# A change to a kernel

A Trainium2 kernel in raw Bass for eight cores. Each change is traced through the code before it is run; then its result is given, and at the end why.

## The inputs

From the reference program:

~~~python
D_MODEL = 4096
BATCH = 4
SEQ = 2048
DEPTH = 1
ATTN_WIDTH = D_MODEL // 2
CONV_WIDTH = D_MODEL - ATTN_WIDTH
MIX_WIDTH = ATTN_WIDTH + CONV_WIDTH
HEAD_DIM = 128
V_HEAD_DIM = 2 * HEAD_DIM
N_DIFF_HEADS = ATTN_WIDTH // V_HEAD_DIM
CONV_GROUP = 128
N_CONV_GROUPS = CONV_WIDTH // CONV_GROUP
CONV_TAPS = 31
ROPE_THETA = 500000.0
ROPE_DIM = HEAD_DIM // 4
D_FF = -(-8 * D_MODEL // (3 * 256)) * 256
Q_BLOCK = 128
Q_COLS = N_DIFF_HEADS * 2 * HEAD_DIM
K_COLS = N_DIFF_HEADS * 2 * HEAD_DIM
V_COLS = N_DIFF_HEADS * V_HEAD_DIM
GLU_COLS = 2 * CONV_WIDTH
N_IN = Q_COLS + K_COLS + V_COLS + GLU_COLS
DEEPNORM_ALPHA = (2 * DEPTH) ** 0.25
DEEPNORM_BETA = (8 * DEPTH) ** -0.25
LN_EPS = 1e-5
MAX_POS_OFFSET = 1024
kernel_name = 'hybrid_diffattn_conformer_deepnorm'
def setup_inputs(seed: int = 0) -> dict:
    key = jax.random.key(seed)
    ks = jax.random.split(key, 24)
    f32 = jnp.float32
    L, D, F = DEPTH, D_MODEL, D_FF
    def nrm(k, shape, scale):
        return jax.random.normal(k, shape, f32) * scale
    x = nrm(ks[0], (BATCH, SEQ, D), 1.0)
    offset = jax.random.randint(ks[1], (BATCH, 1), 0, MAX_POS_OFFSET, dtype=jnp.int32)
    positions = offset + jnp.arange(SEQ, dtype=jnp.int32)[None, :]
    w_in = nrm(ks[2], (L, D, N_IN), D ** -0.5)
    b_glu = nrm(ks[3], (L, GLU_COLS), 0.02)
    conv_w = nrm(ks[4], (L, CONV_TAPS, CONV_WIDTH), CONV_TAPS ** -0.5)
    conv_b = nrm(ks[5], (L, CONV_WIDTH), 0.02)
    conv_ln_g = 1.0 + nrm(ks[6], (L, CONV_WIDTH), 0.02)
    conv_ln_b = nrm(ks[7], (L, CONV_WIDTH), 0.02)
    lam_q1 = nrm(ks[8], (L, HEAD_DIM), 0.1)
    lam_k1 = nrm(ks[9], (L, HEAD_DIM), 0.1)
    lam_q2 = nrm(ks[10], (L, HEAD_DIM), 0.1)
    lam_k2 = nrm(ks[11], (L, HEAD_DIM), 0.1)
    subln_g = 1.0 + nrm(ks[12], (L, V_HEAD_DIM), 0.02)
    w_o = nrm(ks[13], (L, MIX_WIDTH, D), MIX_WIDTH ** -0.5 * DEEPNORM_BETA)
    ln1_g = 1.0 + nrm(ks[14], (L, D), 0.02)
    ln1_b = nrm(ks[15], (L, D), 0.02)
    w_gate = nrm(ks[16], (L, D, F), D ** -0.5)
    w_up = nrm(ks[17], (L, D, F), D ** -0.5)
    w_down = nrm(ks[18], (L, F, D), F ** -0.5 * DEEPNORM_BETA)
    ln2_g = 1.0 + nrm(ks[19], (L, D), 0.02)
    ln2_b = nrm(ks[20], (L, D), 0.02)
    return {'x': x, 'positions': positions, 'w_in': w_in, 'b_glu': b_glu,
            'conv_w': conv_w, 'conv_b': conv_b, 'conv_ln_g': conv_ln_g, 'conv_ln_b': conv_ln_b,
            'lam_q1': lam_q1, 'lam_k1': lam_k1, 'lam_q2': lam_q2, 'lam_k2': lam_k2,
            'subln_g': subln_g, 'w_o': w_o, 'ln1_g': ln1_g, 'ln1_b': ln1_b,
            'w_gate': w_gate, 'w_up': w_up, 'w_down': w_down, 'ln2_g': ln2_g, 'ln2_b': ln2_b}
~~~

## The kernel

This version passes the check below. Parts that the changes do not touch are left out, as marked.

~~~python
import itertools
import math
import numpy as np
import concourse.bass as bass
import concourse.mybir as mybir
from concourse.bass_utils import run_bass_kernel_spmd
F32 = mybir.dt.float32
BF16 = mybir.dt.bfloat16
I32 = mybir.dt.int32
AF = mybir.ActivationFunctionType
ALU = mybir.AluOpType
AX = mybir.AxisListType
D = 4096
S = 2048
# ... lines 15 to 19 left out
NFB = DFF // 128
# ... lines 21 to 26 left out
W_K = 16
# ... lines 28 to 31 left out
W_GT = 112
W_UP = 112 + NFB
# ... lines 34 to 39 left out
WOS = 5
# ... lines 41 to 57 left out
NVST = 4
# ... lines 59 to 64 stand in the diff
        self.sem = sem
# ... lines 66 to 68 left out
    def inc(self, key, step=1):
        self.n += step
        self.now[key] = self.n
        return self.sem, step
    def at(self, key):
        return (self.sem, 1) if self.ref is None else (self.sem, self.ref[key])
# ... lines 75 to 83 left out
def dvt(n):
    return (150.0 + 1.042 * n) * 1e-3
# ... lines 86 to 95 left out
        self.i, self.kind, self.bank, self.n, self.rows, self.nk, self.prev = i, kind, bank, n, rows, nk, prev
        self.km = self.mate = None
# ... lines 98 to 101 left out
        self.slot, self.half, self.w, self.prev = slot, half, w, prev
        self.c0, self.s0, self.n = c0, s0, n
        self.first = None
        self.end = None
class Ring:
    def __init__(self, ids):
        self.ids = list(ids)
        self.i = 0
    def next(self):
        self.i += 1
        return self.ids[(self.i - 1) % len(self.ids)]
# ... lines 113 to 115 left out
    def new(self, name, shape, dt):
        n = int(np.prod(shape[1:])) * (2 if dt == BF16 else 4)
        assert self.cur + n <= self.top, (self.tag, name, self.cur, n, self.top)
        t = self.nc.alloc_sbuf_tensor_at(self.tag + name, list(shape), dt, offset=self.cur)
        self.cur = (self.cur + n + 31) // 32 * 32
        return t
# ... lines 122 to 126 left out
        self.first = i == 0
        self.end = i == len(k.qtiles) - 1
# ... lines 129 to 138 left out
        self.done = [[], [], []]
class Kind:
    def __init__(self, nc, env, kind):
        self.env = env
        self.kind = kind
        self.T = TB if kind else TA
# ... lines 145 to 149 left out
        self.G = self.T // 2
        self.NCH = 1 if self.G <= 512 else 2
        self.CW = self.G // self.NCH
# ... lines 153 to 159 stand in the diff
        kind, T, XN, G, KEYS = self.kind, self.T, self.XN, self.G, self.KEYS
# ... lines 161 to 182 left out
        if kind:
            self.tabs.append((m.new("cosp", [128, XB0], F32), m.new("sinp", [128, XB0], F32)))
            p2 = m.cur
        self.tabs.append((m.new("cos", [128, XN], F32), m.new("sin", [128, XN], F32)))
# ... lines 187 to 194 stand in the diff
        m = Mem(nc, tag + "s", slot0)
# ... lines 196 to 230 left out
        self.FIN = (256, 384, 320) if kind else (288, 448, 352)
# ... lines 232 to 242 left out
        self.MH = [m.new(f"mh{i}", [128, 32, G], BF16) for i in range(2)]
# ... lines 244 to 250 stand in the diff
        self.LTMP = m.new("ltmp", [128, G], F32)
        assert m.cur <= slot0 + 8 * 8192
# ... lines 253 to 258 left out
        self.FACC = [fa, m.new("facc1", [128, 32, self.FIN[1]], F32), fc]
        nt = max(self.FIN)
        self.MEANB = m.new("meanb", [128, T], F32)
        self.FSQC = [m.new(f"fsqc{i}", [128, nt], F32) for i in range(3)]
        self.FSQ = m.new("fsq", [128, nt], F32)
        self.RSTD = m.new("rstd", [128, nt], F32)
# ... lines 265 to 270 left out
    def job(self, kind, ring, n, rows=128, nk=32):
# ... lines 272 to 279 left out
        f.end = j.i
# ... lines 281 to 295 left out
    def vjobs(self, h, tiles, ring, km=None):
        sls = [self.load_slot(W_V + 2 * h + q, self.ringsl) for q in range(2)]
        for x0, g0, rows in tiles:
            j = self.job("v", ring, 256, rows)
            j.slots, j.x0, j.h, j.g0, j.km = [s[0] for s in sls], x0, h, g0, km
            for q in range(2):
                for half in range(2):
                    self.use(j, 16 * q + 8 * half, sls[q][1][half])
            j.vst, j.vst_prev = self.vst_n % NVST, self.vst_job[self.vst_n % NVST]
            self.vst_job[j.vst] = j.i
            self.vst_n += 1
            self.need["v", h].append(j)
            yield j
# ... lines 309 to 322 left out
    def qkjobs(self, name, wbase, o, chunks, tab, scale, ring, part=None):
        todo = list(range(8)) if part is None else [0, 1] if part == 0 else [2 * part, 2 * part + 1]
        if todo[0] == 0:
            s1, s2 = self.load_slot(wbase + 8 * o, self.ringsl), self.load_slot(wbase + 8 * o + 1, self.ringsl)
            for x0, d0, n in chunks:
                j1 = self.wjob("r1", ring, s1, x0, n)
                yield j1
                j2 = self.wjob("r2", ring, s2, x0, n)
                self.rope_pair(j1, j2, name, o, tab, d0, scale)
                yield j2
            todo = todo[2:]
        for i in todo:
            s = self.load_slot(wbase + 8 * o + i, self.ringsl)
            for x0, d0, n in chunks:
                j = self.wjob("s", ring, s, x0, n)
                self.store_job(j, name, o, i, d0, scale)
                yield j
    def glu_jobs(self, g, ring, sl, skip=()):
# ... lines 341 to 344 left out
    def glu_pair(self, g, c0, n, ring, sl, km=None):
        jg = self.wjob("g", ring, sl[1], self.GX + c0, n)
        ja = self.wjob("a", ring, sl[0], self.GX + c0, n)
        jg.km = ja.km = km
# ... lines 349 to 355 left out
        yield ja
# ... lines 357 to 363 stand in the diff
        self.td = max(self.td, self.tp) + (dvt(j.n) if j.kind == "a" else 6 * dvt(j.n))
        self.dve.append(("job", j))
# ... lines 366 to 373 stand in the diff
    def order(self):
        kind, T, XN = self.kind, self.T, self.XN
        self.J, self.pool, self.dve, self.taps = [], [], [], []
# ... lines 377 to 382 left out
        names = [(n, o) for n in ("k", "q", "pk") for o in range(2)] + [(n, h) for n in ("v", "pv") for h in range(8)]
# ... lines 384 to 389 stand in the diff
        self.gchunks = splits(self.CCW - self.GC)
        ringall, ringg, ringp = Ring(range(8)), Ring(range(4)), Ring(range(4, 8))
# ... lines 392 to 394 left out
        for half in range(2):
# ... lines 396 to 404 left out
        self.tp = 105.0
# ... lines 406 to 411 left out
        own_q = [(self.XO + c0, c0, n) for c0, n in splits(T)]
        own_k = [(c0, self.KOFF + c0, n) for c0, n in splits(XN)]
# ... lines 414 to 420 stand in the diff
        def items(todo, tab, kc, vt, pre, ring):
            for it in todo:
                nm, o = it[0], it[1]
                part = it[2] if len(it) > 2 else None
# ... lines 425 to 428 left out
                else:
                    yield from self.vjobs(o, vt, ring)
        rest = items(other, own, own_k, own_v, "", ringp)
# ... lines 432 to 438 stand in the diff
                if j is None:
# ... lines 440 to 446 left out
        while any(j.kind == "r1" and j.mate is None for j in self.J):
            j = next(rest)
            self.ran(j)
# ... lines 450 to 462 stand in the diff
            prev_v = [(128 * i, 128 * i, 128) for i in range(8)]
# ... lines 464 to 487 left out
        for dc in range(32):
# ... lines 489 to 492 left out
            for c in range(self.NCH):
                j = self.job("o", ringp, self.CW, nk=16)
# ... lines 495 to 500 stand in the diff
        self.wo_end = [self.bank_job[b] for b in (0, 1)]
        self.ln_weave()
    def of_bank(self, b, n):
        return next((j for j in self.J[n - 1::-1] if j.bank == b), None)
    def ln_weave(self):
        end = self.n_own if self.kind else self.n_proj
        quanta = [j for j in self.J[self.n_front:end] for _ in range(j.nk // 4)]
        pos = 0
        self.ln_fill = [[0] * 16 for _ in range(3)]
        self.ln_done = [[[] for _ in range(16)] for _ in range(3)]
# ... lines 511 to 519 left out
        G = self.G
# ... lines 521 to 536 left out
        self.td = max(self.td, self.tp) + 8.0
# ... lines 538 to 544 left out
        done = {j.i for p in self.ln_done for g in p for j in g}
        self.ln_rest = len(quanta) - pos if self.kind else 0
        self.ln_left = [j for j in self.J[self.n_front:self.n_att] if j.i not in done] if self.kind else []
    def attention(self):
        kind, T = self.kind, self.T
# ... lines 550 to 598 left out
        self.head_need = [need(h) for h in range(8)]
        first = self.n_att if kind else self.n_front
        quanta = [j for j in self.J[first:] for _ in range(j.nk // 4)]
        if not kind:
            quanta = quanta[self.ln_pos:]
        self.fill_at = first if kind else self.n_front
        done_at = {}
        for i, j in enumerate(quanta):
# ... lines 607 to 617 stand in the diff
        for n, a in enumerate(self.slots):
# ... lines 619 to 645 left out
        done = {j.i: n for n, a in enumerate(self.slots) for p in a.done for j in p}
# ... lines 647 to 649 left out
    def units(self):
        NCH = self.NCH
        pairs = [[i] for i in range(8)] if NCH == 1 else [[2 * i, 2 * i + 1] for i in range(4)]
        self.U, self.U_prev, self.F = {}, {}, {}
        held, pin = [None] * 8, set()
        self.rounds = [list(range(sum(ROUNDS[:r]), sum(ROUNDS[:r + 1]))) for r in range(NPAR + 1)]
        seq = []
        def take(key, groups):
            while set(groups[0]) & pin:
                groups.append(groups.pop(0))
            banks = groups.pop(0)
            groups.append(banks)
            self.U[key] = banks
            self.U_prev[key] = [p for p in {held[b]: None for b in banks} if p is not None]
            for b in banks:
                held[b] = key
            return set(banks)
        ring = Ring(range(WOS))
        for dc in range(32):
# ... lines 669 to 677 left out
        for dc in range(32):
            take(("wo", 1, dc), pairs)
            self.c_slot(("wo", 1, dc), W_O + dc, ring, ("wo", 1, dc))
# ... lines 681 to 695 stand in the diff
                if fb >= FIRST:
                    for q, w in (("g", W_GT), ("u", W_UP)):
# ... lines 698 to 709 left out
            else:
                for fi, fb in enumerate(fbs):
                    self.c_slot(("dn", fb), W_DW + NPAN + fi, ring, ("fn", 2, 31))
# ... lines 713 to 718 stand in the diff
                if f and dc == 5:
                    take(("q2", f - 1), ones)
# ... lines 721 to 728 left out
        for half in range(2):
# ... lines 730 to 734 left out
    def unit(self, key, c):
        return self.BK[self.U[key][c]][:, 0:self.CW]
# ... lines 737 to 739 left out
    def bank(self, key, n):
        return self.BK[self.U[key][0]][:, 0:n]
    def gv(self, ap):
        return ap.rearrange("p (c w) -> p c w", c=self.NCH)
class Sigs:
    def __init__(self, sem):
# ... lines 746 to 750 left out
        def many(name, n):
            return [s(f"{name}{i}") for i in range(n)]
# ... lines 753 to 758 left out
        self.act_ev, self.glu, self.rope, self.tap = s("act_ev"), s("glu"), s("rope"), s("tap")
        self.stg_st = [sem(f"stg_st{y}") for y in range(NSTG)]
        self.vst_st, self.cvs_st = many("vst_st", NVST), many("cvs_st", 2)
# ... lines 762 to 765 left out
        self.qth_ld, self.kth_ld, self.vh_ld, self.mst_st = many("qth_ld", 2), many("kth_ld", 2), many("vh_ld", 2), many("mst_st", 2)
# ... lines 767 to 771 left out
        self.xresp_ld, self.mh_ld, self.wo_ev = many("xresp_ld", 2), many("mh_ld", 8), s("wo_ev")
# ... lines 773 to 784 stand in the diff
        if j.kind == "r1":
            return self.rope.at((j.mate.i, 4))
        if j.kind == "r2":
            return self.rope.at((j.i, 4))
        if j.kind == "o":
            return self.wo_ev.at(j.i)
        return self.act_ev.at(j.i)
    def unit(self, key):
        if key[0] == "g":
            return self.g_act.at(key)
        if key[0] in ("s1", "q1"):
            return self.nmul.at((1, key[1], 31))
        if key[0] == "q2":
            return self.lnv_a.at((2, key[1], "rt"))
        if key[0] == "mn":
            return self.mean.at(key[1])
        return self.c_ev.at(key)
# ... lines 802 to 804 left out
    sp.dma_start(out=k.CST[:, :], in_=k.env["cst"]).then_inc(*S.cst_ld.inc(0, 16))
    sp.dma_start(out=k.TMPC[:, :], in_=k.env["tmp"]).then_inc(*S.tmp_ld.inc(0, 16))
# ... lines 807 to 810 left out
        sp.dma_start(out=k.VI[:, :], in_=k.env["posb"][:, p0:p0 + k.HW]).then_inc(*S.vi_ld.inc(t, 16))
def dve_setup(v, k, S):
    n, T = S.set_v, k.TMPC
# ... lines 814 to 816 left out
    v.tensor_copy(out=k.MASK[:, :], in_=T[:, T_MASK:T_MASK + 128])
    v.memset(k.ONESC[:, :], 1.0 / 2048.0)
# ... lines 819 to 825 stand in the diff
        v.tensor_tensor(out=k.PR0[:, :], in0=T[:, a:a + 128], in1=T[:, a + 128:a + 256], op=ALU.mult).then_inc(*n.inc(("pr", q)))
# ... lines 827 to 899 left out
def pe_jobs(pe, k, S, i0, i1):
    i = i0
    while i < i1:
        km = k.J[i].km
# ... lines 904 to 918 left out
def act_evac(a, k, S, j):
    bank = k.BK[j.bank]
# ... lines 921 to 927 left out
        y, before = j.st[0]
# ... lines 929 to 935 left out
    elif j.kind == "v":
# ... lines 937 to 939 left out
        a.activation(out=k.VST[j.vst][0:j.rows, :], in_=bank[0:j.rows, 0:256], func=AF.Copy).then_inc(*S.act_ev.inc(j.i))
        a.wait_ge(*S.act_ev.at(j.i))
# ... lines 942 to 952 stand in the diff
        n, sc, r = j.n, j.scale, S.rope
        p1, p2 = k.BK[j.mate.bank][:, 0:n], k.BK[j.bank][:, 0:n]
# ... lines 955 to 969 left out
    elif j.kind == "o":
# ... lines 971 to 974 left out
        v.scalar_tensor_tensor(out=k.ACC[:, j.dc, cs], in0=k.XRESP[x][:, cs], scalar=ALPHA, in1=k.BK[j.bank][:, 0:j.n],
                               op0=ALU.mult, op1=ALU.add).then_inc(*S.wo_ev.inc(j.i))
def sp_rope(sp, k, S, j):
    dst = (k.env["kts"] if j.dst == "k" else k.env["qts"])[j.o]
    for q in range(2):
        y = j.st[q][0]
# ... lines 981 to 998 stand in the diff
    sp.dma_start(out=k.env["cvd"][g, :, 0:k.T], in_=k.CVS[g % 2][:, :]).then_inc(*S.cvs_st[g % 2].inc(g, 16))
def pool_loads(p, k, S):
# ... lines 1001 to 1005 left out
    for what, f in k.pool:
# ... lines 1007 to 1023 left out
        elif what == "xprev":
            if f < 7:
                p.wait_ge(*S.xt_free.at(f))
            else:
                p.wait_ge(*S.job_mm.at(max(j.i for j in k.J if j.km == 1)))
            for c in (4 * f, 4 * f + 2):
                p.dma_start(out=k.XT[:, c:c + 2, 0:XB0], in_=prv[:, c:c + 2, 0:XB0]).then_inc(*S.xt_ld[f].inc("prev", 16))
        elif what == "wo_start":
            p.wait_ge(*S.norm.at((1, 15)))
        elif what == "xres":
            if f >= 2:
# ... lines 1035 to 1045 stand in the diff
def pe_ln(pe, k, S, quarters):
    SB, QB = ln_banks(k)
    for j in k.ln_bank_jobs:
        pe.wait_ge(*S.evac(j))
    pe.wait_ge(*S.set_v.at("consts"))
    for p in range(3):
        for g in range(16):
            for _ in range(k.ln_fill[p][g]):
                next(quarters)
            if p == 2:
# ... lines 1056 to 1061 stand in the diff
                pe.matmul(k.BK[SB[p][c]][:, 0:k.CW], lhsT=k.ONESC[:, :], rhs=k.CV[:, g, cs], start=(g == 0), stop=(g == 15))
# ... lines 1063 to 1113 left out
        v.reciprocal(out=k.VAR[:, :], in_=k.VAR[:, :]).then_inc(*S.var_v.inc((p, 1)))
# ... lines 1115 to 1142 left out
def sp_ln(sp, k, S):
    mts, cvd, G = k.env["mts"], k.env["cvd"], k.G
# ... lines 1145 to 1148 left out
        sp.dma_start(out=k.CV[:, g, :], in_=cvd[g, :, p * G:(p + 1) * G]).then_inc(*S.cv_ld[g].inc(p, 16))
    def store(p, g):
        sp.wait_ge(*S.silu.at((p, g)))
        sp.dma_start(out=mts[16 + g, :, p * G:(p + 1) * G], in_=k.MS[g % 2][:, :]).then_inc(*S.ms_st[g % 2].inc((p, g), 16))
    sp.wait_ge(*S.job_mm.at(k.n_front - 1))
    done = [j[0] for what, j in k.dve[:k.dve_front] if what == "tap" and j[1] == 30]
    for g in done:
        load(0, g)
    for what, j in k.dve[k.dve_front:]:
        if what == "job" and j.kind == "r2":
            sp_rope(sp, k, S, j)
# ... lines 1160 to 1166 stand in the diff
            load(1, g)
            store(0, g)
        if g >= 3:
# ... lines 1170 to 1175 stand in the diff
                sp_rope(sp, k, S, j)
        store(1, g)
def pe_attention(pe, k, S, quarters):
    for j in k.att_bank_jobs:
        pe.wait_ge(*S.evac(j))
    pe.wait_ge(*S.norm.at((1, 15)))
    for _ in range(k.must0):
# ... lines 1183 to 1213 left out
        for _ in range(sl.fill[0]):
# ... lines 1215 to 1227 left out
        for _ in range(sl.fill[1]):
# ... lines 1229 to 1241 left out
        for _ in range(sl.fill[2]):
# ... lines 1243 to 1291 left out
            v.tensor_reduce(out=L, in_=fct, axis=AX.X, op=ALU.add).then_inc(*S.fac.inc((f.idx, "sum")))
# ... lines 1293 to 1362 left out
def sp_head_load(sp, k, S, h):
    x, o, T, KEYS = h % 2, h // 4, k.T, k.KEYS
    stored = {}
    for j in k.head_need[h]:
        if j.kind == "v":
            stored["v", j.vst] = j.i
        else:
            for y, before in j.st:
                stored["s", y] = max(before + 1, stored.get(("s", y), 0))
    for (what, y), key in stored.items():
        if what == "v":
            sp.wait_ge(*S.vst_st[y].at(key))
        else:
            sp.wait_ge(S.stg_st[y], 16 * key)
    if h >= 2:
        sp.wait_ge(*S.pv_mm.at(k.head_end[h - 2]))
    for dst, dram, n, sig in ((k.QTH[x], k.env["qts"], T, S.qth_ld[x]), (k.KTH[x], k.env["kts"], KEYS, S.kth_ld[x])):
        for m in range(2):
            c = (2 * h + m) % 8
            for r0, r1, s0 in ((0, 16, 16 * c), (16, 32, 128 + 16 * c), (32, 128, 256 + 96 * c)):
                sp.dma_start(out=dst[r0:r1, m, 0:n], in_=dram[o, s0:s0 + r1 - r0, 0:n]).then_inc(*sig.inc(h, 16))
    nf = KEYS // 128
    vsd = k.env["vsd"]
    for i in range(0, nf, 8):
        sp.dma_start(out=k.VH[x][:, i:i + 8, :], in_=vsd[h, 128 * i:128 * (i + 8), :].rearrange("(t p) c -> p t c", p=128)).then_inc(*S.vh_ld[x].inc(h, 16))
    if KEYS % 128:
        sp.dma_start(out=k.VH[x][0:KEYS % 128, nf, :], in_=vsd[h, 128 * nf:KEYS, :]).then_inc(*S.vh_ld[x].inc(h, 16))
def sp_mix_load(sp, k, S, gi, half):
# ... lines 1391 to 1398 stand in the diff
        if j.kind == "r2":
# ... lines 1400 to 1424 left out
    for prev in k.U_prev[key]:
        pe.wait_ge(*S.unit(prev))
def pe_slot(pe, S, fills):
    for f in fills:
        pe.wait_ge(*S.slot_ld[f.slot][f.half].at(f))
def pe_wo(pe, k, S, gi, dc, n):
# ... lines 1431 to 1434 left out
    base = f.half * 2048 if n == 16 else 0
    for c in range(k.NCH):
# ... lines 1437 to 1443 stand in the diff
def pe_gu(pe, k, S, q, gi, fb, fills):
# ... lines 1445 to 1478 left out
    pe.matmul(k.bank(key, n), lhsT=k.ONESF[:, :], rhs=k.FSQ[:, 0:n], start=True, stop=True).then_inc(*S.c_mm.inc(key))
# ... lines 1480 to 1484 left out
    for dc in range(32):
        pe_wo(pe, k, S, 0, dc, 16)
    pe_ln1(pe, k, S, 0)
    for dc in range(32):
        pe_wo(pe, k, S, 1, dc, 32)
    for gi in range(2):
        pe.wait_ge(*S.mh_act.at((gi, 31)))
        for fb in range(FIRST):
# ... lines 1493 to 1497 left out
        for fb in fbs:
# ... lines 1499 to 1504 left out
        for dc in range(32):
# ... lines 1506 to 1522 left out
        for dc in range(32):
# ... lines 1524 to 1554 left out
    v.reciprocal(out=k.unit_all(uq), in_=k.gv(k.LTMP[:, :])).then_inc(*S.lnv_v.inc((1, gi, "rec")))
    v.wait_ge(*S.lnv_v.at((1, gi, "rec")))
def dve_norm1(v, k, S, gi, dc):
    acc = k.gv(k.ACC[:, dc, :])
# ... lines 1559 to 1563 left out
    for half in f:
        v.wait_ge(*S.slot_ld[half.slot][half.half].at(half))
    v.tensor_reduce(out=k.WB[:, n:n + 1], in_=k.SL[f[0].slot][:, :], axis=AX.X, op=ALU.add).then_inc(*S.wsum.inc((n, "sum")))
# ... lines 1567 to 1571 left out
def dve_psum(v, k, S, dc, gi, pin):
    cs = slice(gi * k.G, (gi + 1) * k.G)
    v.wait_ge(*S.c_ev.at(("dn", NPAR - 1, dc, gi)))
    if dc == 0:
        v.tensor_copy(out=k.PSV[:, cs], in_=pin[:, :]).then_inc(*S.psv.inc((0, gi)))
        return
    v.wait_ge(*S.psv.at((dc - 1, gi)))
    v.tensor_tensor(out=k.PSV[:, cs], in0=k.PSV[:, cs], in1=pin[:, :], op=ALU.add).then_inc(*S.psv.inc((dc, gi)))
def dve_last_add(v, k, S, f, dc):
    key, acc = ("fn", f, dc), k.FACC[f][:, dc, :]
    v.wait_ge(*S.c_mm.at(key))
    v.wait_ge(*S.psub.at((f, dc)))
# ... lines 1584 to 1604 stand in the diff
                        ALU.mult, ALU.add).then_inc(*S.dve_out.inc((f, dc)))
def dve_tail(v, k, S):
    for f in range(3):
        done = 0
        for dc in range(33):
# ... lines 1610 to 1621 left out
    for dc in k.dve_mul(2):
# ... lines 1623 to 1629 left out
def dve_gu(v, k, S, r, gi, fb):
    key = ("u", gi, fb)
    fi = fb - k.rounds[r][0]
    v.wait_ge(*S.g_act.at(("g", gi, fb)))
    v.wait_ge(*S.c_mm.at(key))
    if r:
        v.wait_ge(*S.c_mm.at(("dn", r - 1, 31, 1)))
    else:
        v.wait_ge(*S.acc_act.at((1, fb if early(gi, fb) else 31)))
    v.tensor_tensor(out=k.gv(k.HID[:, fi, gi * k.G:(gi + 1) * k.G]), in0=k.gv(silu_tile(k, gi, fb)[:, :]), in1=k.unit_all(key),
                    op=ALU.mult).then_inc(*S.c_ev.inc(key))
def dve_ff(v, k, S):
    v.wait_ge(*S.mst_st[0].at(6))
    v.wait_ge(*S.mst_st[1].at(7))
    for dc in range(32):
        key = ("wo", 0, dc)
        acc = k.gv(k.ACC[:, dc, :])
# ... lines 1647 to 1651 left out
    for dc in range(32):
# ... lines 1653 to 1657 left out
        v.scalar_tensor_tensor(out=k.gv(k.ACC[:, dc, :]), in0=k.gv(k.XRES[x][:, :]), scalar=ALPHA, in1=k.unit_all(key),
                               op0=ALU.mult, op1=ALU.add).then_inc(*S.c_ev.inc(key))
        dve_sums(v, k, S, 1, dc)
# ... lines 1661 to 1668 stand in the diff
    for r, fbs in enumerate(k.rounds):
        for fb in fbs:
# ... lines 1671 to 1677 left out
        for dc in range(32):
            for gi in range(2):
                key, n = ("dn", r, dc, gi), 64 * r + 2 * dc + gi
                pin = k.gv(k.PIN[n % 4][:, :])
# ... lines 1682 to 1687 left out
def pool_sub(p, k, S, f, dc):
    n, t0, acc = k.FIN[f], k.FT0[f], k.FACC[f][:, dc, :]
    p.wait_ge(*S.fin_ld[dc % 8].at((f, dc)))
    p.wait_ge(*S.mean.at(f))
    p.tensor_tensor(out=acc, in0=acc, in1=k.MEANB[:, t0:t0 + n], op=ALU.subtract).then_inc(*S.psub.inc((f, dc)))
def pool_scale(p, k, S, f, dc):
    acc = k.FACC[f][:, dc, :]
    p.wait_ge(*S.lnv_v.at((2, f, "rec")))
    p.wait_ge(*S.c_ev.at(("fn", f, dc)))
    p.wait_ge(*S.fsqc.at((f, dc)))
    p.tensor_tensor(out=acc, in0=acc, in1=k.RSTD[:, 0:k.FIN[f]], op=ALU.mult).then_inc(*S.pmul.inc((f, dc)))
def pool_tail(p, k, S):
    for f in range(3):
        done = 0
        for dc in range(32):
# ... lines 1703 to 1708 left out
    for dc in k.pool_mul(2):
        pool_scale(p, k, S, 2, dc)
def act_sqc(a, k, S, gi, dc):
    a.wait_ge(*S.c_ev.at(("wo", gi, dc)))
    if gi or dc >= 2:
        a.wait_ge(*S.sqv.at((gi, dc - 2) if dc >= 2 else (0, 30 + dc)))
    a.activation(out=k.SQC[dc % 2][:, :], in_=k.ACC[:, dc, :], func=AF.Square).then_inc(*S.sqc.inc((gi, dc)))
def act_var1(a, k, S, gi):
    us = ("s1", gi)
    a.wait_ge(*S.c_mm.at(us))
    a.activation(out=k.gv(k.LTMP[:, :]), in_=k.unit_all(us), func=AF.Square).then_inc(*S.lnv_a.inc((1, gi, "sq")))
# ... lines 1720 to 1731 stand in the diff
    key, n = ("g", gi, fb), gu_index(gi, fb)
# ... lines 1733 to 1738 stand in the diff
def act_mean(a, k, S, f):
    n, t0, key = k.FIN[f], k.FT0[f], ("mn", f)
    a.wait_ge(*S.c_mm.at(key))
    a.activation(out=k.MEANB[:, t0:t0 + n], in_=k.bank(key, n), func=AF.Copy).then_inc(*S.mean.inc(f))
def act_last_sq(a, k, S, f, dc):
    a.wait_ge(*S.c_ev.at(("fn", f, dc)))
    if dc >= 3:
# ... lines 1746 to 1752 stand in the diff
    if f:
        a.wait_ge(*S.nmul.at((2, f - 1, k.dve_mul(f - 1)[-1])))
        a.wait_ge(*S.pmul.at((f - 1, k.pool_mul(f - 1)[-1])))
    a.activation(out=k.RSTD[:, 0:n], in_=k.bank(key, n), func=AF.Sqrt, bias=k.EPSC[:, 0:1], scale=1.0).then_inc(*S.lnv_a.inc((2, f, "rt")))
def act_out(a, k, S, f, dc):
    acc = k.FACC[f][:, dc, :]
    if dc in k.pool_mul(f):
        a.wait_ge(*S.pmul.at((f, dc)))
    else:
        a.wait_ge(*S.nmul.at((2, f, dc)))
    a.activation(out=acc, in_=acc, func=AF.Identity, scale=k.CST[:, C_LN2G + dc:C_LN2G + dc + 1],
                 bias=k.CST[:, C_LN2B + dc:C_LN2B + dc + 1]).then_inc(*S.ost_act.inc((f, dc)))
def act_tail(a, k, S):
    for f in range(3):
        act_mean(a, k, S, f)
    for f in range(4):
        mine = [dc for dc in range(32) if dc not in k.dve_out(f - 1)] if f else []
        done = 0
        for dc in range(32):
            if f < 3:
                act_last_sq(a, k, S, f, dc)
            if f and dc == (7 if f < 3 else 0):
                act_rt2(a, k, S, f - 1)
            while done < (len(mine) if f == 3 or dc == 31 else max(0, dc - 12) * len(mine) // 20):
                act_out(a, k, S, f - 1, mine[done])
                done += 1
def act_ff(a, k, S):
    a.wait_ge(*S.mst_st[0].at(6))
    a.wait_ge(*S.mst_st[1].at(7))
    for dc in range(32):
        act_sqc(a, k, S, 0, dc)
    act_var1(a, k, S, 0)
# ... lines 1785 to 1794 stand in the diff
    for fb in range(FIRST, NFB):
        for gi in range(2):
# ... lines 1797 to 1803 stand in the diff
    dc, gi = n % 64 // 2, n % 2
    if n >= 4:
        sp.wait_ge(*S.pin_st[n % 4].at(n - 4))
        if n - 4 >= 64 * (NPAR - 1):
            sp.wait_ge(*S.psv.at(((n - 4) % 64 // 2, (n - 4) % 2)))
    sp.dma_start(out=k.PIN[n % 4][:, :], in_=k.env["hres"][dc, :, gi * k.G:(gi + 1) * k.G]).then_inc(*S.pin_ld[n % 4].inc(n, 16))
def sp_out(sp, k, S, f, dc):
# ... lines 1811 to 1814 left out
    sp.dma_start(out=yt[:, dc, k.FT0[f]:k.FT0[f] + k.FIN[f]], in_=k.FACC[f][:, dc, :]).then_inc(*S.ost_st[dc % 8].inc((f, dc), 16))
def sp_fin(sp, k, S, f, dc):
# ... lines 1817 to 1819 left out
    sp.dma_start(out=k.FACC[f][:, dc, :], in_=k.env["hres"][dc, :, t0:t0 + k.FIN[f]]).then_inc(*S.fin_ld[dc % 8].inc((f, dc), 16))
def sp_ff(sp, k, S):
# ... lines 1822 to 1827 stand in the diff
    sp_mix_load(sp, k, S, 1, 0)
    xres = k.env["xto"].rearrange("(c p) t -> p c t", p=128)
    for dc in range(34):
        if dc < 32:
            if dc >= 2:
                sp.wait_ge(*S.c_ev.at(("wo", 1, dc - 2)))
            sp.dma_start(out=k.XRES[dc % 2][:, :], in_=xres[:, dc, k.XO + k.G:k.XO + 2 * k.G]).then_inc(*S.xres_ld[dc % 2].inc(dc, 16))
        if dc >= 2:
            sp_res(sp, k, S, 0, dc - 2)
# ... lines 1837 to 1844 stand in the diff
        dc, gi = n % 64 // 2, n % 2
        sp.wait_ge(*S.c_ev.at(("dn", n // 64, dc, gi)))
        sp.dma_start(out=k.env["hres"][dc, :, gi * k.G:(gi + 1) * k.G], in_=k.PIN[n % 4][:, :]).then_inc(*S.pin_st[n % 4].inc(n, 16))
        if n + 3 < 64 * NPAR:
            sp_pin(sp, k, S, n + 3)
    for n in range(64 * NPAR - 4, 64 * NPAR):
        sp.wait_ge(*S.pin_st[n % 4].at(n))
    sp.wait_ge(*S.psv.at((31, 1)))
    for dc in range(32):
        sp_fin(sp, k, S, 0, dc)
    sp.wait_ge(*S.c_mm.at(("u", 1, NFB - 1)))
    for dc in range(32):
# ... lines 1857 to 1871 left out
        for dc in range(32):
            sp_out(sp, k, S, f, dc)
    for dc in range(24, 32):
# ... lines 1875 to 1880 left out
        for _ in range(k.ln_rest):
# ... lines 1882 to 1886 left out
    for _ in quarters:
# ... lines 1888 to 1939 left out
        kind=dr("kind", [1, 16], I32, "ExternalInput"),
# ... lines 1941 to 1947 left out
        PS=nc.alloc_psum_tensor("ps", [128, 4096], F32),
# ... lines 1949 to 1955 left out
    for kind in range(2):
# ... lines 1957 to 2008 left out
    for dc in range(32):
        put_s(W_O + dc, w_o, slice(128 * dc, 128 * (dc + 1)))
    for fb in range(NFB):
# ... lines 2012 to 2016 left out
        part = w_down[f0 * 128:(f0 + n) * 128].reshape(n, 128, 32, 128)
        for dc in range(32):
# ... lines 2019 to 2048 left out
        for kind in range(2):
# ... lines 2050 to 2062 left out
    res = run_bass_kernel_spmd(nc, in_maps, core_ids=list(range(8)))
# ... lines 2064 to 2068 left out
~~~

## The check

Each version is built for the chip and then run in the instruction-level simulator with its race detector on. The run must end, and the outputs must be finite and agree with the reference within bounds. A version can fail by a data race, a semaphore race, a deadlock, NaN or inf, wrong values, a read of memory that it has not written, or a refusal by the build. The simulator fills memory that was never written with NaN and refuses most reads of bytes that still belong to an earlier tile.

## Change 1, to the kernel above

~~~diff
--- before.py
+++ after.py
@@ -59,6 +59,7 @@
 NEP = 7
 NPR = 3
 SPAIR = (2, 4)
+NCC = 4
 BT, BO = 6, 7
 class Sig:
     def __init__(self, sem):
@@ -153,7 +154,12 @@
         self.PS = env["PS"]
         self.BK = [self.PS[:, 512 * i:512 * (i + 1)] for i in range(8)]
         self.memory(nc)
+        self.lead = 0
         self.order()
+        if not kind:
+            self.lead = sum(len(done) for done in self.ln_done[0])
+            self.order()
+            assert self.lead == sum(len(done) for done in self.ln_done[0])
         self.attention()
         self.units()
     def memory(self, nc):
@@ -187,8 +193,8 @@
         if not kind:
             p2 = m.cur
         self.CCW = 32 + T
-        self.CC = [m.new(f"cc{i}", [128, self.CCW], F32) for i in range(2)]
-        self.A2 = [m.new(f"a2{i}", [128, T], F32) for i in range(2)]
+        self.CC = [m.new(f"cc{i}", [128, self.CCW], F32) for i in range(NCC)]
+        self.A2 = [m.new(f"a2{i}", [128, T], F32) for i in range(NCC)]
         self.SG = [m.new(f"sg{i}", [128, 512], F32) for i in range(2)]
         self.CVS = [m.new(f"cvs{i}", [128, T], BF16) for i in range(2)]
         self.HW = XB0 if kind else TA
@@ -244,7 +250,7 @@
         self.WB = m.new("wb", [128, ROUNDS[-1]], F32)
         m = Mem(nc, tag + "w", slot0 + WOS * 8192)
         self.XRES = [m.new(f"xres{i}", [128, G], F32) for i in range(2)]
-        self.RES = [m.new(f"res{i}", [128, G], F32) for i in range(2)]
+        self.RES = [m.new(f"res{i}", [128, G], F32) for i in range(4)]
         self.SQC = [m.new(f"sqc{i}", [128, G], F32) for i in range(2)]
         self.SUMV = m.new("sumv", [128, G], F32)
         self.SQV = m.new("sqv", [128, G], F32)
@@ -357,7 +363,7 @@
     def ran(self, j, share=1.0):
         self.tp += mmt(j.n, j.nk) * share
     def evacuated(self, j):
-        while self.taps and (self.td < self.tp or (j.kind == "a" and self.taps[0][0] <= j.g - 2)):
+        while self.taps and (self.td < self.tp or (j.kind == "a" and self.taps[0][0] <= j.g - NCC)):
             self.tap()
         if j.kind not in ("a", "r2"):
             return
@@ -366,8 +372,10 @@
         if j.kind == "a" and j.c0 == self.gchunks[-1][0]:
             self.taps += [(j.g, t) for t in range(31)]
     def tap(self):
-        g, t = self.taps.pop(0)
-        self.td += dvt(self.T) + 0.06
+        other = [i for i, (g, t) in enumerate(self.taps) if g == self.taps[0][0] + 1][:1]
+        g, t = self.taps.pop(other[0] if other and self.turn else 0)
+        self.turn = not self.turn
+        self.td += dvt(self.T) + (0.09 if other else 0.16)
         self.dve.append(("tap", (g, t)))
         if t == 30:
             self.conv_end[g] = self.td
@@ -384,6 +392,7 @@
         self.need = {n: [] for n in names}
         self.conv_end = {}
         self.tp = self.td = 0.0
+        self.turn = False
         self.ringsl, self.ringgl = Ring(range(4)), Ring(range(4, 8))
         self.GX = 32 if kind else 0
         self.GC = 0 if kind else 32
@@ -414,7 +423,7 @@
         own_v = [(128 * i, self.KOFF + 128 * i, min(128, XN - 128 * i)) for i in range(-(-XN // 128))]
         own = 1 if kind else 0
         if kind:
-            other = [("q", 0), ("q", 1), ("k", 0), ("k", 1)] + [("v", h) for h in range(7)]
+            other = [("q", 0), ("q", 1), ("k", 0), ("k", 1, 0), ("k", 1, 1)] + [("v", h) for h in range(8)]
         else:
             other = [("k", 0), ("q", 0), ("v", 0), ("v", 1), ("k", 1, 0), ("k", 1, 1), ("v", 2), ("k", 1, 2), ("k", 1, 3), ("v", 3),
                      ("q", 1, 0), ("q", 1, 1), ("v", 4), ("q", 1, 2), ("q", 1, 3), ("v", 5), ("v", 6), ("v", 7)]
@@ -432,7 +441,7 @@
         for g in range(2, 16):
             while True:
                 left = min(31, len(self.taps))
-                end = self.conv_end.get(g - 2, max(self.td, self.tp) + left * (dvt(T) + 0.06))
+                end = 0.0 if g < NCC else self.conv_end.get(g - NCC, max(self.td, self.tp) + left * (dvt(T) + 0.09))
                 if end <= self.tp + 12.0:
                     break
                 j = next(rest, None)
@@ -450,13 +459,16 @@
             self.evacuated(j)
         self.n_front = len(self.J)
         self.dve_front = len(self.dve)
-        ringp.ids = [0, 1, 5, 6, 7] if kind else [0, 1]
-        for j in rest:
-            pass
+        ringp.ids = [0, 1, 5, 6, 7] if kind else [0, 1, 6, 7] if self.lead else [0, 1]
+        for i, j in enumerate(rest):
+            if not kind and i + 1 == self.lead:
+                ringp.ids = [0, 1]
         self.n_own = len(self.J)
         if kind:
             ringp.ids = list(range(8))
-            list(self.vjobs(7, own_v, ringp, km=1))
+            for part in (2, 3):
+                for j in self.qkjobs("k", W_K, 1, own_k, 1, 1.0, ringp, part):
+                    j.km = 1
             sls = [self.load_slot(W_K + i, self.ringsl) for i in range(4)]
             self.pool += [("xprev", q) for q in range(8)]
             prev_k = [(c0, c0, n) for c0, n in splits(XB0)]
@@ -495,6 +507,7 @@
                 j.slot, j.half, j.dc, j.c = s, dc % 2, dc, c
                 self.use(j, 0, f)
                 self.wo_job[dc, c] = j.i
+        self.lead_jobs = [j for j in (self.of_bank(b, self.n_front + self.lead) for b in (6, 7)) if j] if self.lead else []
         ln = range(2, 8) if self.NCH == 2 else range(2, 5)
         self.ln_bank_jobs = [j for j in (self.of_bank(b, self.n_front) for b in ln) if j]
         self.att_bank_jobs = [j for j in (self.of_bank(b, self.n_att if kind else self.n_front) for b in range(2, 8)) if j]
@@ -607,11 +620,11 @@
             done_at[j.i] = i + 1
         proj = sum(1 for j in quanta if j.i < self.n_proj)
         must = [max([done_at.get(j.i, 0) for j in self.head_need[h]] + [0]) for h in range(8)]
-        self.must0 = must[0] + (0 if kind else 4)
+        self.must0 = must[0] + (24 if kind else 4)
         cost = [0.0]
         for j in quanta:
             cost.append(cost[-1] + mmt(j.n, 4))
-        total = len(quanta) - 16
+        total = len(quanta) - (16 if kind else 48)
         weight = [0.5 + a.qk[0].chunks[a.qk[1]][1] / 512.0 if a.qk else 0.8 for a in self.slots]
         goals = [(self.head_slot[h] - 9, cost[must[h]], must[h]) for h in range(1, 8)] + [(len(self.slots) - 1, cost[total], total)]
         pos, gap = self.must0, 0
@@ -681,15 +694,15 @@
         pin.clear()
         for gi in range(2):
             for fb in range(FIRST):
-                for q, w in (("g", W_GT), ("u", W_UP)):
+                for i, (q, w) in enumerate((("g", W_GT), ("u", W_UP))):
+                    if gi and 2 * fb + i == WOS:
+                        self.pool.append(("ln_end", None))
+                        ring = Ring([5, 6, 7] + [ring.next() for _ in range(WOS)])
                     take((q, gi, fb), pairs)
                     self.c_slot((q, gi, fb), w + fb, ring, (q, gi, fb))
                     if (q, gi, fb) == ("g", 0, 0):
                         pin |= take(("s1", 1), pairs) | take(("q1", 1), pairs)
-            if gi == 0:
-                self.pool.append(("ln_end", None))
-                ring = Ring(range(8))
-                pin.clear()
+            pin.clear()
         self.wsum_at = {}
         for r, fbs in enumerate(self.rounds):
             for i, fb in enumerate(fbs):
@@ -713,6 +726,7 @@
         ones = [[i] for i in range(8)]
         for f in range(3):
             take(("mn", f), ones)
+        pin |= take(("fs", 0), ones) | take(("rs", 0), ones)
         for f in range(3):
             for dc in range(32):
                 take(("fn", f, dc), ones)
@@ -773,12 +787,11 @@
         self.c_mm, self.c_ev, self.g_act = s("c_mm"), s("c_ev"), s("g_act")
         self.xres_ld, self.ost_st = many("xres_ld", 2), many("ost_st", 8)
         self.sumv, self.sqc, self.sqv = s("sumv"), s("sqc"), s("sqv")
-        self.res_st, self.pin_ld, self.pin_st = many("res_st", 2), many("pin_ld", 4), many("pin_st", 4)
+        self.res_st, self.pin_ld, self.pin_st = many("res_st", 4), many("pin_ld", 4), many("pin_st", 4)
         self.psv, self.wsum, self.mean, self.psub, self.pmul = s("psv"), s("wsum"), s("mean"), s("psub"), s("pmul")
         self.fsqc, self.fsq, self.dve_out = s("fsqc"), s("fsq"), s("dve_out")
         self.lnv_a, self.lnv_v, self.nsub, self.nmul = s("lnv_a"), s("lnv_v"), s("nsub"), s("nmul")
         self.mh_act, self.acc_act, self.ost_act = s("mh_act"), s("acc_act"), s("ost_act")
-        self.mh2_ld = many("mh2_ld", 8)
     def evac(self, j):
         if j.kind == "a":
             return self.glu.at(j.i)
@@ -819,7 +832,7 @@
     v.memset(k.ONESF[:, :], 1.0 / D)
     v.memset(k.EPSC[:, :], EPS)
     if not k.kind:
-        for x in range(2):
+        for x in range(NCC):
             v.memset(k.CC[x][:, 0:32], 0.0)
     for q in range(2):
         a = T_LAMV + 256 * q
@@ -942,11 +955,11 @@
         a.dma_start(out=k.env["vsd"][j.h, j.g0:j.g0 + j.rows, :], in_=k.VST[j.vst][0:j.rows, :]).then_inc(*S.vst_st[j.vst].inc(j.i, 16))
 def dve_evac(v, k, S, j):
     if j.kind == "a":
-        x = j.g % 2
+        x = j.g % NCC
         v.wait_ge(*S.job_mm.at(j.i))
         v.wait_ge(*S.act_ev.at(j.mate.i))
-        if j.g >= 2:
-            v.wait_ge(*S.tap.at((j.g - 2, 30)))
+        if j.g >= NCC:
+            v.wait_ge(*S.tap.at((j.g - NCC, 30)))
         v.scalar_tensor_tensor(out=k.CC[x][:, k.GC + j.c0:k.GC + j.c0 + j.n], in0=k.BK[j.bank][:, 0:j.n], scalar=k.CST[:, C_BGLU + j.g:C_BGLU + j.g + 1],
                                in1=k.SG[j.sg][:, 0:j.n], op0=ALU.add, op1=ALU.mult).then_inc(*S.glu.inc(j.i))
     elif j.kind == "r2":
@@ -981,18 +994,18 @@
         sp.wait_ge(*S.rope.at((j.i, 3 * q + 2)))
         sp.dma_start(out=dst[q * 128:(q + 1) * 128, j.d0:j.d0 + j.n], in_=k.STG[y][:, 0:j.n]).then_inc(S.stg_st[y], 16)
 def dve_tap(v, k, S, g, t):
-    x, T = g % 2, k.T
+    x, T = g % NCC, k.T
     w = k.CST[:, C_CONVW + g * 31 + t:C_CONVW + g * 31 + t + 1]
     if t == 0:
         v.wait_ge(*S.glu.at(max(j.i for j in k.J if j.kind == "a" and j.g == g)))
-        if g >= 2:
-            v.wait_ge(*S.tap.at((g - 2, 30)))
+        if g >= NCC:
+            v.wait_ge(*S.tap.at((g - NCC, 30)))
         v.tensor_scalar(k.A2[x][:, :], k.CC[x][:, 2:2 + T], w, k.CST[:, C_CONVB + g:C_CONVB + g + 1], ALU.mult, ALU.add).then_inc(*S.tap.inc((g, t)))
         return
     v.wait_ge(*S.tap.at((g, t - 1)))
     if t == 30 and g >= 2:
-        v.wait_ge(*S.cvs_st[x].at(g - 2))
-    v.scalar_tensor_tensor(out=(k.CVS if t == 30 else k.A2)[x][:, :], in0=k.CC[x][:, 2 + t:2 + t + T], scalar=w, in1=k.A2[x][:, :],
+        v.wait_ge(*S.cvs_st[g % 2].at(g - 2))
+    v.scalar_tensor_tensor(out=(k.CVS[g % 2] if t == 30 else k.A2[x])[:, :], in0=k.CC[x][:, 2 + t:2 + t + T], scalar=w, in1=k.A2[x][:, :],
                            op0=ALU.mult, op1=ALU.add).then_inc(*S.tap.inc((g, t)))
 def sp_conv(sp, k, S, g):
     sp.wait_ge(*S.tap.at((g, 30)))
@@ -1035,11 +1048,11 @@
                 p.wait_ge(*S.wo_ev.at(k.wo_job[f - 2, k.NCH - 1]))
             p.dma_start(out=k.XRESP[f % 2][:, :], in_=xres[:, f, 0:k.G]).then_inc(*S.xresp_ld[f % 2].inc(f, 16))
         elif what == "att_end":
-            p.wait_ge(*S.mst_st[0].at(6))
-            p.wait_ge(*S.mst_st[1].at(7))
+            for q in range(4, 8):
+                p.wait_ge(*S.mh_ld[q].at((0, 0)))
         elif what == "ln_end":
-            for x in range(2):
-                p.wait_ge(*S.res_st[x].at((1, 30 + x)))
+            for x in range(4):
+                p.wait_ge(*S.res_st[x].at((1, 28 + x)))
             p.wait_ge(*S.c_ev.at(("u", 0, FIRST - 1)))
 def ln_banks(k):
     return ([[2, 3], [6, 7]], [4, 5]) if k.NCH == 2 else ([[2], [4]], [3])
@@ -1056,6 +1069,8 @@
                 continue
             if p == 1 and g == 0:
                 pe.wait_ge(*S.var_v.at((0, 1)))
+                for j in k.lead_jobs:
+                    pe.wait_ge(*S.evac(j))
             pe.wait_ge(*S.sq.at((p, g)))
             for c in range(k.NCH):
                 cs = slice(c * k.CW, (c + 1) * k.CW)
@@ -1160,7 +1175,9 @@
         elif what == "tap" and j[1] == 30:
             sp_conv(sp, k, S, j[0])
             load(0, j[0])
-    if not k.kind:
+    late = [j.i for j in k.head_need[0]]
+    at = None if k.kind else max([0] + [16 * p + g + 1 for p in range(3) for g in range(16) for j in k.ln_done[p][g] if j.i in late])
+    if at is not None and at <= 16:
         sp_head_load(sp, k, S, 0)
     for g in range(19):
         if g < 16:
@@ -1170,6 +1187,9 @@
             for j in k.ln_done[1][g - 3]:
                 if j.kind == "r2":
                     sp_rope(sp, k, S, j)
+            if at == 16 + g - 2 and at > 16:
+                sp_head_load(sp, k, S, 0)
+    assert at is None or at < 33
     for g in range(16):
         for j in k.ln_done[2][g]:
             if j.kind == "r2":
@@ -1391,8 +1411,10 @@
     for q in range(4):
         c = 16 * half + 4 * q
         p = mpos(c)
+        if gi:
+            sp.wait_ge(*S.mh_ld[p // 4].at((0, half)))
         sp.dma_start(out=k.MH[gi][:, p:p + 4, :], in_=k.env["mts"][c:c + 4, :, gi * k.G:(gi + 1) * k.G].rearrange("c p t -> p c t")).then_inc(
-            *(S.mh2_ld if gi else S.mh_ld)[p // 4].inc((gi, half), 16))
+            *S.mh_ld[p // 4].inc((gi, half), 16))
 def sp_attention(sp, k, S):
     sp.wait_ge(*S.norm.at((1, 15)))
     for j in k.att_pre:
@@ -1437,7 +1459,7 @@
         for kc in range(n):
             p = 16 + kc if n == 16 else mpos(kc)
             if dc == 0 and c == 0 and p % 4 == 0:
-                pe.wait_ge(*(S.mh2_ld if gi else S.mh_ld)[p // 4].at((gi, 0 if p >= 16 else 1)))
+                pe.wait_ge(*S.mh_ld[p // 4].at((gi, 0 if p >= 16 else 1)))
             m = pe.matmul(k.unit(key, c), lhsT=k.SL[f.slot][:, base + kc * 128:base + (kc + 1) * 128],
                           rhs=k.MH[gi][:, p, c * k.CW:(c + 1) * k.CW], start=(kc == 0), stop=(kc == n - 1))
     m.then_inc(*S.c_mm.inc(key))
@@ -1584,21 +1606,26 @@
     v.tensor_tensor(out=acc, in0=acc, in1=k.bank(key, k.FIN[f]), op=ALU.add).then_inc(*S.c_ev.inc(key))
 def dve_last_sq(v, k, S, f, dc):
     n = k.FIN[f]
+    run = k.bank(("fs", 0), n)
     v.wait_ge(*S.fsqc.at((f, dc)))
     if dc > 1:
         v.wait_ge(*S.fsq.at((f, dc - 1)))
-    elif f:
+    if dc == 31 and f:
         v.wait_ge(*S.c_mm.at(("q2", f - 1)))
-    first = k.FSQC[0][:, 0:n] if dc == 1 else k.FSQ[:, 0:n]
-    v.tensor_tensor(out=k.FSQ[:, 0:n], in0=first, in1=k.FSQC[dc % 3][:, 0:n], op=ALU.add).then_inc(*S.fsq.inc((f, dc)))
+    v.tensor_tensor(out=k.FSQ[:, 0:n] if dc == 31 else run, in0=run, in1=k.FSQC[dc % 3][:, 0:n], op=ALU.add).then_inc(*S.fsq.inc((f, dc)))
 def dve_rstd(v, k, S, f):
     n = k.FIN[f]
     v.wait_ge(*S.lnv_a.at((2, f, "rt")))
+    if f == 0:
+        for prev in k.U_prev["rs", 0]:
+            v.wait_ge(*S.unit(prev))
     v.reciprocal(out=k.RSTD[:, 0:n], in_=k.RSTD[:, 0:n]).then_inc(*S.lnv_v.inc((2, f, "rec")))
     v.wait_ge(*S.lnv_v.at((2, f, "rec")))
+    v.tensor_copy(out=k.bank(("rs", 0), n), in_=k.RSTD[:, 0:n]).then_inc(*S.lnv_v.inc((2, f, "copy")))
+    v.wait_ge(*S.lnv_v.at((2, f, "copy")))
 def dve_scale(v, k, S, f, dc):
     n, acc = k.FIN[f], k.FACC[f][:, dc, :]
-    v.tensor_tensor(out=acc, in0=acc, in1=k.RSTD[:, 0:n], op=ALU.mult).then_inc(*S.nmul.inc((2, f, dc)))
+    v.tensor_tensor(out=acc, in0=acc, in1=k.bank(("rs", 0), n), op=ALU.mult).then_inc(*S.nmul.inc((2, f, dc)))
     if dc in k.dve_out(f):
         v.wait_ge(*S.nmul.at((2, f, dc)))
         v.tensor_scalar(acc, acc, k.CST[:, C_LN2G + dc:C_LN2G + dc + 1], k.CST[:, C_LN2B + dc:C_LN2B + dc + 1],
@@ -1661,8 +1688,8 @@
     dve_var1(v, k, S, 1)
     for dc in range(32):
         dve_norm1(v, k, S, 1, dc)
-        if dc in (5, 15, 25):
-            dve_gu(v, k, S, 0, 0, dc // 10)
+        if dc in (2, 9, 18):
+            dve_gu(v, k, S, 0, 0, dc // 9)
     dve_gu(v, k, S, 0, 0, 3)
     for fb in range(FIRST):
         dve_gu(v, k, S, 0, 1, fb)
@@ -1720,12 +1747,12 @@
     a.wait_ge(*S.lnv_v.at((1, gi, "var")))
     a.activation(out=k.LTMP[:, :], in_=k.LTMP[:, :], func=AF.Sqrt, bias=k.EPSC[:, 0:1], scale=1.0).then_inc(*S.lnv_a.inc((1, gi, "rt")))
 def act_norm1(a, k, S, gi, dc):
-    x = dc % 2
+    x = dc % 4
     a.wait_ge(*S.nmul.at((1, gi, dc)))
     a.activation(out=k.MH[gi][:, dc, :], in_=k.ACC[:, dc, :], func=AF.Identity, scale=k.CST[:, C_LN1G + dc:C_LN1G + dc + 1],
                  bias=k.CST[:, C_LN1B + dc:C_LN1B + dc + 1]).then_inc(*S.mh_act.inc((gi, dc)))
-    if gi or dc >= 2:
-        a.wait_ge(*S.res_st[x].at((gi, dc - 2) if dc >= 2 else (0, 30 + dc)))
+    if gi or dc >= 4:
+        a.wait_ge(*S.res_st[x].at((gi, dc - 4) if dc >= 4 else (0, 28 + dc)))
     a.activation(out=k.RES[x][:, :], in_=k.ACC[:, dc, :], func=AF.Identity, scale=k.AG1[:, dc:dc + 1],
                  bias=k.AB1[:, dc:dc + 1]).then_inc(*S.acc_act.inc((gi, dc)))
 def act_gu(a, k, S, gi, fb):
@@ -1733,6 +1760,8 @@
     a.wait_ge(*S.c_mm.at(key))
     if not early(gi, fb):
         a.wait_ge(*S.acc_act.at((1, 31)))
+    elif fb < 2:
+        a.wait_ge(*S.sqv.at((1, 30 + fb)))
     if n >= 2:
         a.wait_ge(*S.c_ev.at(("u",) + ((n - 2) // FIRST, (n - 2) % FIRST) if n - 2 < 2 * FIRST else ("u", n % 2, (n - 2) // 2)))
     a.activation(out=k.gv(silu_tile(k, gi, fb)[:, :]), in_=k.unit_all(key), func=AF.Silu).then_inc(*S.g_act.inc(key))
@@ -1746,7 +1775,11 @@
         a.wait_ge(*S.fsq.at((f, max(1, dc - 3))))
     elif f:
         a.wait_ge(*S.fsq.at((f - 1, 31)))
-    a.activation(out=k.FSQC[dc % 3][:, 0:k.FIN[f]], in_=k.FACC[f][:, dc, :], func=AF.Square).then_inc(*S.fsqc.inc((f, dc)))
+    if f == 0 and dc == 0:
+        for prev in k.U_prev["fs", 0]:
+            a.wait_ge(*S.unit(prev))
+    out = k.FSQC[dc % 3][:, 0:k.FIN[f]] if dc else k.bank(("fs", 0), k.FIN[f])
+    a.activation(out=out, in_=k.FACC[f][:, dc, :], func=AF.Square).then_inc(*S.fsqc.inc((f, dc)))
 def act_rt2(a, k, S, f):
     n, key = k.FIN[f], ("q2", f)
     a.wait_ge(*S.c_mm.at(key))
@@ -1785,10 +1818,11 @@
     for dc in range(32):
         act_norm1(a, k, S, 0, dc)
         act_sqc(a, k, S, 1, dc)
+    act_gu(a, k, S, 0, 0)
     act_var1(a, k, S, 1)
     for dc in range(32):
-        if dc in (1, 10, 20, 29):
-            act_gu(a, k, S, 0, dc // 9)
+        if dc in (4, 14, 23):
+            act_gu(a, k, S, 0, (dc + 5) // 9)
         act_norm1(a, k, S, 1, dc)
     for fb in range(FIRST):
         act_gu(a, k, S, 1, fb)
@@ -1797,7 +1831,7 @@
             act_gu(a, k, S, gi, fb)
     act_tail(a, k, S)
 def sp_res(sp, k, S, gi, dc):
-    x = dc % 2
+    x = dc % 4
     sp.wait_ge(*S.acc_act.at((gi, dc)))
     sp.dma_start(out=k.env["hres"][dc, :, gi * k.G:(gi + 1) * k.G], in_=k.RES[x][:, :]).then_inc(*S.res_st[x].inc((gi, dc), 16))
 def sp_pin(sp, k, S, n):
@@ -1822,6 +1856,8 @@
     sp.wait_ge(*S.mst_st[0].at(6))
     sp.wait_ge(*S.mst_st[1].at(7))
     sp_mix_load(sp, k, S, 0, 0)
+    for q in range(4, 8):
+        sp.wait_ge(*S.mh_ld[q].at((0, 0)))
     for dc in (30, 31):
         sp.wait_ge(*S.wo_ev.at(k.wo_job[dc, k.NCH - 1]))
     sp_mix_load(sp, k, S, 1, 1)
@@ -1837,8 +1873,8 @@
     for dc in range(32):
         sp_res(sp, k, S, 1, dc)
     for gi in range(2):
-        for x in range(2):
-            sp.wait_ge(*S.res_st[x].at((gi, 30 + x)))
+        for x in range(4):
+            sp.wait_ge(*S.res_st[x].at((gi, 28 + x)))
     for n in range(3):
         sp_pin(sp, k, S, n)
     for n in range(64 * NPAR):
~~~

### Trace

1. Hunks in order.
   - NCC=4: CC, A2 grow from 2 to 4 tiles.
   - `order()` runs twice for kind 0, giving `lead`.
   - RES and res_st go to 4.
   - `evacuated`, `tap`: taps of g and g+1 alternate.
   - Kind 1 job order: v7 moves forward, k1 parts 2 and 3 get km=1.
   - Lead jobs use banks 0, 1, 6, 7; `lead_jobs` is waited on in `pe_ln`.
   - must0 and total change.
   - `ln_end` moves to the sixth gi=1 load.
   - Pinned banks "fs", "rs".
   - mh2_ld merges into mh_ld.
   - `att_end` waits on mh_ld.
   - Late head-0 load.
   - The sum of squares runs in PSUM; RSTD gets a PSUM copy.
   - gate/up positions move in DVE and ACT.

2. Space. FIN sums give T=1088 (kind 0) and 960, so G=544 and 480. The "w" region is 3*8192=24576 bytes. XRES 2, RES 4, SQC 2, SUMV, SQV, LTMP make 11 tiles of 2176 = 23936 bytes, each a multiple of 32. It fits with 640 spare. CC and A2 add 2*4480+2*4352=17664 bytes; the other tenants there are left out, so no sum can be formed.

3. Taps. Could CC or A2 be overwritten early? x=g%4. The evacuation waits `S.tap.at((g - NCC, 30))`, and `evacuated` drains while `taps[0][0] <= j.g - NCC`; the list stays sorted by g, so tap (0,30) is emitted before the write for g=4. At g=15 the partner is 11. No self-wait arises.
   Alternation may start with g+1, so (g+1,30) can precede (g,30). CVS is by g%2, so those two use different tiles. g+2 joins only when g has left the list, so same-parity stores stay in order, as `cvs_st[g % 2].at(g - 2)` needs. SP walks the same dve list, so its order matches. Columns 0:32 of all four CC are zeroed by `for x in range(NCC)`.

4. Kind 1 jobs. Parts 0 and 1 cover tiles 0–3, parts 2 and 3 cover 4–7: all eight k tiles once. The km group is 4 slots times 2 chunks = 8 jobs on 8 banks, provided XN splits in two; own_v was eight tiles too. Four slots match `Ring(range(4))`. The pool loads the next W_K slots, which need the group finished, then xprev; the group needs neither. The km branch of `pe_jobs` is left out.

5. Lead. The first pass has lead=0, the second changes only bank ids; the assert holds the count. `for i, j in enumerate(rest)` sets ids to [0,1] after job lead-1 is yielded, before the next bank is drawn. Pass 0 sums sit on banks 2–5, pass 1 on 4–7, and before g=0 of pass 1 PE waits `S.evac(j)` for the last lead job on each of 6 and 7.
   Could that job be an r1 whose mate comes later on PE? Its evac is `rope.at((j.mate.i, 4))`, and an r2 whose matmul came after this wait would deadlock. The group's fill runs first (`next(quarters)` precedes the wait), so an r2 in the next quarters can still land. Whether lead cuts an r1/r2 pair depends on counts from omitted lines. Resetting of the counters in the second `order()` is likewise partly left out.

6. Head 0 load. `at` is 16p+g+1 for the latest needed job. In the loop, ln_done[1][g-3] has index 16+g-2, exactly the test, after its `sp_rope`. at=17 fires at g=3, at=32 at g=18; the assert refuses 33. Each value above 16 fires once.

7. Slots 5–7. Loads of gi=1: g0, u0, g1, u1, g2 use the five-slot ring; u2 (2*2+1=5) comes after `ln_end`. That waits res_st (1,28..31), which follows acc_act and nmul (1,31), and c_ev u(0,FIRST-1). XRES, SQC, LTMP are read before those. Does PE stall? What `ln_end` needs comes from gi=0 units and norm1, none needing u2. No cycle.

8. RES. ACT at dc=4 waits res_st(gi,0); at gi=1, dc=0 it waits (0,28), same x. The closing waits name 28+x for x 0..3. One store per semaphore is in flight.

9. mh_ld. gi=1 adds to the same semaphore; SP first waits `mh_ld[p // 4].at((0, half))`, so 16 is met only by the first load and 32 only by both. This respects the Trainium skill's DMA page, where two DMAs in flight on one semaphore can satisfy a wait early. `att_end` waits on loads that SP issues after mst_st, so the old condition is implied. The (0,1) load feeds the "o" jobs whose wo_ev SP has already awaited.

10. Gate/up order. ACT now runs gu(0,0) before var1(1). The added `sqv.at((1, 30 + fb))` covers SQC[fb], if `silu_tile` (left out) reuses it. Trips: DVE gu0 after dc=2 needs g_act 0 and acc_act(1,0); ACT reaches norm1(1,0) needing only nmul(1,0). ACT gu1 precedes norm1(1,4), DVE gu1 follows dc=9. ACT gu2 before dc=14 needs c_ev u0; gu3 before 23 needs u1, already at DVE dc=9. No cycle. PE's g(0,0) appears to precede ln1(1), as the pin line suggests.

11. Final norm. mn takes banks 0–2, fs 3, rs 4; pin keeps fn and q2 off them. ACT writes fp32 Square into fs after `U_prev` waits, n at most 448 columns: one bank. DVE adds run (PSUM) and FSQC (SBUF): one PSUM tensor input, legal by the PSUM page. fsqc (f,1) follows (f,0) on ACT's FIFO, so the bank is written first. For f=1, dc=0, ACT waits fsq(0,31), so it never meets DVE in that bank. FSQ is written only at dc=31, behind c_mm q2(f-1). FSQC[0] rewritten at dc=3 waits fsq 1, whose only FSQC read is slot 1.
    rs: the reciprocal, its wait, the copy, its wait, then scale. The next copy follows lnv_a rt(f), which waited nmul of f-1; ordered. Pool still reads RSTD in SBUF.

12. Weighing: no printed line gives a fault. The riskiest new accesses are lead jobs on banks 6 and 7, closed by the evac wait unless an r1 is cut from its mate (a deadlock), and the fs bank, closed by fsq(f-1,31). The CC/A2 space remains unformed. A pass is forecast.

Verdict before the run: it passes the check (chance of passing: 75 in 100).

### Result

The version passed the check. It also gave the right result on a Trainium2 chip.

## Why change 1 passed

A near version failed with a data race:

~~~text
PsumBankConflict: PSUM bank conflict (core 0): DVE READ(ps) and the earlier Activation READ(ps) both use PSUM bank 4, partitions 0-31, and nothing orders them: the earlier instruction is Activation instruction #1706 and engine DVE is only synchronized with Activation instructions through #1705.
Prior Instruction I-88057 : ACT Activation out=[dt.float32@aerstd_172_set:[[448, 128], [1, 352]]] in=[dt.float32@ps_set+2048:[[4096, 128], [1, 352]], 0, 1, 0] func=ActivationFunctionType.Copy  update:S[lnv_a]++1
[cut]
~~~

From that version to this one:

~~~diff
--- before.py
+++ after.py
@@ -1620,6 +1620,8 @@
         for prev in k.U_prev["rs", 0]:
             v.wait_ge(*S.unit(prev))
-    v.reciprocal(out=k.bank(("rs", 0), n), in_=k.RSTD[:, 0:n]).then_inc(*S.lnv_v.inc((2, f, "rec")))
+    v.reciprocal(out=k.RSTD[:, 0:n], in_=k.RSTD[:, 0:n]).then_inc(*S.lnv_v.inc((2, f, "rec")))
     v.wait_ge(*S.lnv_v.at((2, f, "rec")))
+    v.tensor_copy(out=k.bank(("rs", 0), n), in_=k.RSTD[:, 0:n]).then_inc(*S.lnv_v.inc((2, f, "copy")))
+    v.wait_ge(*S.lnv_v.at((2, f, "copy")))
 def dve_scale(v, k, S, f, dc):
     n, acc = k.FIN[f], k.FACC[f][:, dc, :]
@@ -1718,5 +1720,5 @@
 def pool_scale(p, k, S, f, dc):
     acc = k.FACC[f][:, dc, :]
-    p.wait_ge(*S.lnv_a.at((2, f, "copy")))
+    p.wait_ge(*S.lnv_v.at((2, f, "rec")))
     p.wait_ge(*S.c_ev.at(("fn", f, dc)))
     p.wait_ge(*S.fsqc.at((f, dc)))
@@ -1786,8 +1788,4 @@
         a.wait_ge(*S.pmul.at((f - 1, k.pool_mul(f - 1)[-1])))
     a.activation(out=k.RSTD[:, 0:n], in_=k.bank(key, n), func=AF.Sqrt, bias=k.EPSC[:, 0:1], scale=1.0).then_inc(*S.lnv_a.inc((2, f, "rt")))
-def act_rstd_copy(a, k, S, f):
-    n = k.FIN[f]
-    a.wait_ge(*S.lnv_v.at((2, f, "rec")))
-    a.activation(out=k.RSTD[:, 0:n], in_=k.bank(("rs", 0), n), func=AF.Copy).then_inc(*S.lnv_a.inc((2, f, "copy")))
 def act_out(a, k, S, f, dc):
     acc = k.FACC[f][:, dc, :]
@@ -1809,6 +1807,4 @@
             if f and dc == (7 if f < 3 else 0):
                 act_rt2(a, k, S, f - 1)
-            if f and dc == (9 if f < 3 else 0):
-                act_rstd_copy(a, k, S, f - 1)
             while done < (len(mine) if f == 3 or dc == 31 else max(0, dc - 12) * len(mine) // 20):
                 act_out(a, k, S, f - 1, mine[done])
~~~

The place that the near version broke was the PSUM bank `("rs", 0)` that holds the reciprocal standard deviation. `dve_scale` reads it for every `dc` in its share, so any other engine reading it needs an order against those reads.

The near version lacked one. DVE wrote the reciprocal into the bank, and ACT copied it out with `in_=k.bank(("rs", 0), n)`, waiting only for `lnv_v` "rec". DVE also went on from "rec" to its multiplies, and only Pool waited for "copy". The message names the ACT Copy reading `ps_set+2048`, which is 4 × 512 and so bank 4, and a DVE read of bank 4. The DVE instruction is not printed, but the multiply in `dve_scale` is the only printed DVE read of that bank in the final norm. The width 352 fits `f` = 2 of kind 0.

Here ACT has no copy. The reciprocal stays in SBUF, `out=k.RSTD[:, 0:n], in_=k.RSTD[:, 0:n]`, and DVE alone fills the bank with `v.tensor_copy(out=k.bank(("rs", 0), n)` and waits for it. Pool reads `RSTD` after "rec".

The message gives the rule that two unordered reads conflict. The Trainium skill's PSUM page agrees: a ScalarE read together with a VectorE read of one bank and quadrant raises `PSUM_COLLISION`. The near version on a chip: not run.

The trace in hindsight. The forecast was right. Step 11 decided it: its "rs" chain, with Pool on `RSTD` in SBUF, has the safe order, though it never says that ACT must stay off that bank, and step 12 ranked lead jobs and "fs" as riskier. Its bank 4 agrees with the message.

Step 10 is false at "needing only nmul(1,0)": for `gi` = 1 and `dc` = 0 `act_norm1` also waits `res_st[x]` at (0, 28), as step 8 itself says. The conclusion stands.

The pass settles for this build the unformed CC/A2 space sum and the r1/r2 cut of step 5. Step 4 (XN in two chunks, the km branch), step 5 (counts), step 9 ("o" jobs) and step 10 (`silu_tile`, the order on PE) rested on left-out lines.

To carry over. When a value is moved into a PSUM bank that one engine reads repeatedly, check that no other engine reads that bank without an order, since read against read conflicts too; a copy kept in SBUF can serve the other engines.
